# A change to a kernel

A Trainium2 kernel in Tile for eight cores. Each change is traced through the code before it is run; then its result is given, and at the end why.

## The inputs

From the reference program:

~~~python
D_MODEL = 1024
BATCH = 1
SEQ = 1024
DEPTH = 1
CTX_LEN = 256
GRID_W = 64
D_RNN = 1024
N_LRU_BLOCKS = 16
LRU_BLOCK = D_RNN // N_LRU_BLOCKS
CONV_W = 4
LRU_C = 8.0
N_HEADS = 16
HEAD_DIM = 64
D_NA = N_HEADS * HEAD_DIM
WIN_R = 8
WIN_C = 16
QBLK_C = 16
KBLK_C = 32
ROPE_BASE = 10000.0
N_EXPERTS = 16
D_EXPERT = 2048
EC_CAPACITY = 2
IN_SIZES = (D_RNN, D_RNN, D_NA, D_NA, D_NA, D_MODEL, D_MODEL)
N_IN = sum(IN_SIZES)
EPS = 1e-6
NEG_INF = -1e30
kernel_name = 'hybrid_rglru_natten_ecmoe_dit_layer'
_drawn_inputs = setup_float32
def setup_float32(seed: int = 0) -> dict:
    key = jax.random.key(0)
    ks = jax.random.split(key, 24)
    f32 = jnp.float32
    def nrm(k, shape, fan_in):
        return jax.random.normal(k, shape, f32) * (fan_in ** -0.5)
    def small(k, shape):
        return 0.02 * jax.random.normal(k, shape, f32)
    u = jax.random.uniform(ks[14], (DEPTH, 2, D_RNN), f32, minval=0.9, maxval=0.999)
    p = u ** (1.0 / LRU_C)
    lam = jnp.log(p) - jnp.log1p(-p)
    return {
        'x': jax.random.normal(ks[0], (BATCH, SEQ, D_MODEL), f32),
        'c': jax.random.normal(ks[1], (BATCH, D_MODEL), f32),
        'ctx': jax.random.normal(ks[2], (BATCH, CTX_LEN, D_MODEL), f32),
        'c_ctx': jax.random.normal(ks[3], (D_MODEL,), f32),
        'w_mod': nrm(ks[4], (DEPTH, D_MODEL, 6 * D_MODEL), D_MODEL),
        'b_mod': small(ks[5], (DEPTH, 6 * D_MODEL)),
        'w_in': nrm(ks[6], (DEPTH, D_MODEL, N_IN), D_MODEL),
        'b_in': small(ks[7], (DEPTH, N_IN)),
        'conv_w': nrm(ks[8], (DEPTH, CONV_W, D_RNN), CONV_W),
        'conv_b': small(ks[9], (DEPTH, D_RNN)),
        'lru_wa': nrm(ks[10], (DEPTH, 2, N_LRU_BLOCKS, LRU_BLOCK, LRU_BLOCK), LRU_BLOCK),
        'lru_ba': small(ks[11], (DEPTH, 2, D_RNN)),
        'lru_wi': nrm(ks[12], (DEPTH, 2, N_LRU_BLOCKS, LRU_BLOCK, LRU_BLOCK), LRU_BLOCK),
        'lru_bi': small(ks[13], (DEPTH, 2, D_RNN)),
        'lru_lambda': lam,
        'na_rpb': 0.1 * jax.random.normal(ks[15], (DEPTH, N_HEADS, 2 * WIN_R - 1, 2 * WIN_C - 1), f32),
        'w_proj_rnn': nrm(ks[16], (DEPTH, D_RNN, D_MODEL), D_RNN),
        'w_proj_na': nrm(ks[17], (DEPTH, D_NA, D_MODEL), D_NA),
        'w_out': nrm(ks[18], (DEPTH, D_MODEL, D_MODEL), D_MODEL),
        'w_router': nrm(ks[19], (DEPTH, D_MODEL, N_EXPERTS), D_MODEL),
        'w_exp_gate': nrm(ks[20], (DEPTH, N_EXPERTS, D_MODEL, D_EXPERT), D_MODEL),
        'w_exp_up': nrm(ks[21], (DEPTH, N_EXPERTS, D_MODEL, D_EXPERT), D_MODEL),
        'w_exp_down': nrm(ks[22], (DEPTH, N_EXPERTS, D_EXPERT, D_MODEL), D_EXPERT),
        'final_norm': 1.0 + small(ks[23], (D_MODEL,)),
    }
def setup_float32(seed=0):
    import zlib
    import numpy as np
    out = dict(_drawn_inputs(seed))
    spreads = {}
    factors = {'lru_ba': 22.211, 'lru_bi': 8.0, 'na_rpb': 23.407, 'final_norm': 8.725}
    for name, (base, spread) in spreads.items():
        noise = np.random.default_rng([zlib.crc32(name.encode()), seed]).standard_normal(out[name].shape)
        drawn = base * np.exp(spread * noise) if base else spread * noise
        out[name] = __import__('jax').numpy.asarray(drawn.astype(out[name].dtype))
    for name, factor in factors.items():
        out[name] = (out[name] * factor).astype(out[name].dtype)
    return out
def setup_inputs():
    return {k: jnp.asarray(v).astype(jnp.bfloat16) for k, v in setup_float32(0).items()}
~~~

## The kernel

This version passes the check below. Parts that the changes do not touch are left out, as marked.

~~~python
from contextlib import ExitStack
import ml_dtypes
import numpy as np
import concourse.bass as bass
from concourse import mybir
from concourse.kernels.custom_comms.mesh import (
    tile_mesh_allgather_device,
    tile_mesh_alltoall_device,
    tile_mesh_reducescatter_device,
)
F32 = mybir.dt.float32
BF16 = mybir.dt.bfloat16
# ... lines 13 to 16 left out
KS = (0, 8, 24, 32)
# ... lines 18 to 34 left out
def _tables():
    bf = ml_dtypes.bfloat16
    ident = np.eye(128, dtype=np.float32)
# ... lines 38 to 52 left out
    trig = np.concatenate([np.cos(ang), np.sin(ang)], axis=1).astype(bf)
# ... lines 54 to 58 left out
    for half in range(2):
        rr = r + 8 * half
        krr = kr + 4 * half
        rs = np.clip(rr - 4, 0, 8)
        rok = (krr[None, :] >= rs[:, None]) & (krr[None, :] < rs[:, None] + 8)
        for ty, j in ((0, 0), (1, 1), (2, 3)):
            cc = 16 * j + c
            cs = np.clip(cc - 8, 0, 48)
            kc = KS[j] + kk
            cok = (kc[None, :] >= cs[:, None]) & (kc[None, :] < cs[:, None] + 16)
            ok = rok[:, None, :, None] & cok[None, :, None, :]
            mask[:, half, ty] = np.where(ok, 0.0, -1e30).reshape(128, 12, 32)
    fcst = np.zeros((128, 1153), np.float32)
    fcst[:, 0:128] = ident
    fcst[:, 128:1152] = np.arange(1024)[None, :]
    fcst[:, 1152] = np.arange(128)
    return cst, trig, mask.reshape(128, 6 * 384).astype(bf), fcst
def kernel(tc, ins, outs):
    nc = tc.nc
    V, S, G, T, SP = nc.vector, nc.scalar, nc.gpsimd, nc.tensor, nc.sync
    pid = nc.partition_id()
# ... lines 80 to 84 left out
    identf_d = nc.inline_tensor(identf_np, name="identf_tab")
    rpb_d = nc.dram_tensor("rpb_pad", [1, 1088], BF16)
    tw_d = nc.dram_tensor("tw_scr", [16, 3 * 38 * 32], BF16)
    xg_d = nc.dram_tensor("xg_scr", [1024, 1024], BF16)
    def dump(name, ap):
        if DBG is not None:
            d = nc.dram_tensor("dbg_" + name, list(ap.shape), ap.dtype)
            SP.dma_start(d[:], ap)
    def mms(out_ap, pairs):
        n = len(pairs)
        for i, (l, r) in enumerate(pairs):
            T.matmul(out_ap, lhsT=l, rhs=r, start=(i == 0), stop=(i == n - 1))
    with (
# ... lines 98 to 103 stand in the diff
        def psM(shape, dt=F32, name="psM"):
            return PS.tile(shape, dt, name=name, tag="mm", bufs=3)
        def ps1(shape, dt=F32, name="ps1"):
            return PS.tile(shape, dt, name=name, tag="sm", bufs=1)
        def flat(ap):
            return ap.rearrange("p a b -> p (a b)")
        cnt = [0]
        def at(kb, shape, dt=BF16, name="t", bufs=None):
            cnt[0] += 1
            kw = {} if bufs is None else {"bufs": bufs, "tag": name}
            nm = f"{name}_{cnt[0]}" if bufs is None else name
            return M.tile(shape, dt, name=nm, offset=int(kb * 1024), **kw)
        SLOTS = [8 * i for i in range(8)] + [98 + 8 * i for i in range(5)] + [64 + 8 * i for i in range(4)]
# ... lines 117 to 119 left out
        ident = cst[:, 0:128]
        rotm = cst[:, 128:256]
        tri = cst[:, 256:384]
        prm = K.tile([128, 24], F32, name="prm")
# ... lines 124 to 132 left out
        if True:
# ... lines 134 to 136 left out
            win = at(84, [128, 8, 7, 128], name="win")
            xT = at(64, [128, 8, 1024], name="xT")
            cT = at(80, [128, 8, 256], name="cT")
            xraw = [at(98 + 2 * i, [128, 1024], name="xraw") for i in range(10)]
            wm = at(126, [128, 8, 6, 128], name="wm")
            wmv = ins["w_mod"][0].rearrange("(p j) (s n) -> p j s n", j=8, s=6)
            SP.dma_start(out=ccb[:, :, 0], in_=ins["c"][0].rearrange("(p j) -> p j", j=8))
            S.dma_start(out=ccb[:, :, 1], in_=ins["c_ctx"][:].rearrange("(p j) -> p j", j=8))
            for s in range(2):
                SP.dma_start(out=wm[:, :, s, :], in_=wmv[:, :, s, bass.ds(pid * 128, 128)])
            S.dma_start(
                out=prmm[:],
# ... lines 149 to 157 stand in the diff
            )
            G.dma_start(out=prmb[:, 7:11], in_=ins["conv_w"][0].rearrange("k p -> p k"))
            G.dma_start(out=prmb[:, 11:12], in_=ins["conv_b"][0].rearrange("(p o) -> p o", o=1))
            G.dma_start(out=prmb[:, 12:14], in_=ins["lru_ba"][0].rearrange("k p -> p k"))
            G.dma_start(out=prmb[:, 14:16], in_=ins["lru_bi"][0].rearrange("k p -> p k"))
            G.dma_start(out=prmb[:, 16:18], in_=ins["lru_lambda"][0].rearrange("k p -> p k"))
# ... lines 164 to 186 stand in the diff
                for hh in range(2):
                    wt[nm, hh] = slot(len(wt))
                    SP.dma_start(out=wt[nm, hh][:], in_=ins[nm][0].rearrange("(j p) n -> p j n", p=128)[:, :, 512 * hh:512 * hh + 512])
            SP.dma_start(out=wrt[:], in_=ins["w_router"][0].rearrange("(j p) e -> p j e", p=128))
            echunks = {}
            def eload(key, t_):
                e, part, a, b = key
                if part == "d":
                    src = ins["w_exp_down"][0, e].rearrange("(k p) d -> p k d", p=128)[:, 8 * b:8 * b + 8, 512 * a:512 * a + 512]
                else:
                    nm = "w_exp_gate" if part == "g" else "w_exp_up"
                    src = ins[nm][0, e].rearrange("(j p) f -> p j f", p=128)[:, :, 512 * a:512 * a + 512]
                SP.dma_start(out=t_[:], in_=src)
                echunks[key] = t_
            order = []
            for e in range(2):
                for q_ in range(4):
                    order += [(e, "g", q_, 0), (e, "u", q_, 0)]
                for dh in range(2):
                    order += [(e, "d", dh, 0), (e, "d", dh, 1)]
            CSLOT = [6, 7] + list(range(8, 17)) + list(range(0, 6)) + [6, 7] + list(range(8, 13))
            def loadc(lo, hi, tok=None):
                for n in range(lo, hi):
                    t_ = slot(CSLOT[n])
                    if tok is not None:
                        G.tensor_copy(out=t_[0:1, 0, 0:1], in_=tok)
                    eload(order[n], t_)
            loadc(0, 2)
            cth = K.tile([128, 16], F32, name="cth")
            ccf = ccb[:].rearrange("p j v -> p (j v)")
            S.activation(out=cth[:], in_=ccf, func=AF.Tanh, scale=0.5)
            V.scalar_tensor_tensor(out=cth[:], in0=cth[:], scalar=1.0, in1=ccf, op0=ALU.add, op1=ALU.mult)
            cs = K.tile([128, 8, 2], BF16, name="cs")
            V.tensor_scalar(out=cs[:].rearrange("p j v -> p (j v)"), in0=cth[:], scalar1=0.5, scalar2=None, op0=ALU.mult)
            V.tensor_copy(out=prm2[:], in_=prmm[:])
            mine1 = K.tile([128, 4], F32, name="mine1")
            pm = ps1([128, 4], name="pm")
            for s in range(2):
                mms(pm[:, 2 * s:2 * s + 2], [(wm[:, j, s, :], cs[:, j, :]) for j in range(8)])
            for s in range(2):
                S.activation(out=mine1[:, 2 * s:2 * s + 2], in_=pm[:, 2 * s:2 * s + 2], func=AF.Identity, bias=prm2[:, s:s + 1])
            tile_mesh_allgather_device(tc, mod1[:], mine1[:], "R p f -> S p R f", replica_groups=GROUPS)
# ... lines 229 to 236 stand in the diff
                    S.activation(out=junk[:], in_=xraw[i][:], func=AF.Square, accum_out=ss[:, i:i + 1])
                else:
                    V.tensor_tensor_reduce(
                        out=junk[:], in0=xraw[i][:], in1=xraw[i][:], scale=1.0, scalar=0.0,
                        op0=ALU.mult, op1=ALU.add, accum_out=ss[:, i:i + 1],
                    )
            def norm(i):
                if i % 2 == 0:
                    S.activation(out=sd[:, i:i + 2], in_=ss[:, i:i + 2], func=AF.Sqrt, scale=1.0 / 1024, bias=epst[:])
                    V.reciprocal(out=rs[:, i:i + 2], in_=sd[:, i:i + 2])
                xh = at(122, [128, 1024], name="xh", bufs=2)
                V.tensor_scalar(out=xh[:], in0=xraw[i][:], scalar1=rs[:, i:i + 1], scalar2=None, op0=ALU.mult)
                pt = psM([128, 8, 128], BF16, name="pt")
                for j in range(8):
                    T.transpose(pt[:, j, :], xh[:, j * 128:(j + 1) * 128], ident)
                dst = xT[:, :, i * 128:(i + 1) * 128] if i < 8 else cT[:, :, (i - 8) * 128:(i - 7) * 128]
                if i % 2 == 0:
                    V.tensor_copy(out=dst, in_=pt[:])
                else:
                    S.copy(out=dst, in_=pt[:])
            stat(0)
            stat(1)
            for g in range(5):
                if g < 4:
                    stat(2 * g + 2)
                    stat(2 * g + 3)
                norm(2 * g)
                norm(2 * g + 1)
            V.tensor_scalar(out=mod1[:, :, 2:4], in0=mod1[:, :, 2:4], scalar1=1.0, scalar2=None, op0=ALU.add)
            for j in range(8):
# ... lines 267 to 418 stand in the diff
            for b in range(2):
                T.transpose(pt[:, b, :], vcT[:, 128 * b:128 * b + 128], ident)
            S.copy(out=vcb[:], in_=pt[:])
            for rb in range(4):
                pt = psM([128, 4, 128], BF16, name="ptv")
# ... lines 424 to 436 stand in the diff
                tg = at(166, [128, 512], name="tg", bufs=1)
                S.activation(out=tg[:], in_=p[:], func=AF.Tanh, scale=0.5, bias=hbg[:, gi:gi + 1])
                G.tensor_scalar(
                    out=sg[:, 4 * c:4 * c + 4, 128 * gi:128 * gi + 128], in0=tg[:].rearrange("p (a b) -> p a b", b=128),
                    scalar1=0.5, scalar2=0.5, op0=ALU.mult, op1=ALU.add,
                )
            def scan(d):
                a_, th, o = gts[d, 2], gts[d, 3], gts[d, 0]
                if d == 0:
                    V.tensor_tensor_scan(out=o[:], data0=a_[:], data1=th[:], initial=0.0, op0=ALU.mult, op1=ALU.add)
                else:
                    V.tensor_tensor_scan(out=o[:, ::-1], data0=a_[:, ::-1], data1=th[:, ::-1], initial=0.0, op0=ALU.mult, op1=ALU.add)
            def yrnn_out():
                hs = gts[0, 2]
                G.tensor_tensor(out=hs[:, 0:1024], in0=gts[0, 0][:, 256:1280], in1=gts[1, 0][:, 0:1024], op=ALU.add)
                V.tensor_tensor(out=flat(yrnn[:]), in0=hs[:, 0:1024], in1=ygl[:], op=ALU.mult)
                tile_mesh_alltoall_device(tc, yrT[:], yrnn[:], replica_groups=GROUPS)
            st = {}
            def stA(it):
                half, j, h = it // 8, (it // 2) % 4, it % 2
                qv = qz[h][:, half, j].rearrange("p r c -> p (r c)")
                kv = kTr[:, 4 * half:4 * half + 12, KS[j]:KS[j] + 32]
                bt = bias[:, half, TY[j] * 2 + h, :]
                sc = psS("sc")
                T.matmul(sc[:, 0, 0:320], lhsT=qv, rhs=kv[:, 0:10, :], start=True, stop=False)
                T.matmul(sc[:, 1, 64:320], lhsT=qv, rhs=kcT[:], start=True, stop=True)
                T.matmul(sc[:, 1, 0:64], lhsT=qv, rhs=kv[:, 10:12, :], start=True, stop=False)
                T.matmul(sc[:, 0, 0:320], lhsT=ident, rhs=bt[:, 0:320], start=False, stop=True)
                T.matmul(sc[:, 1, 0:64], lhsT=ident, rhs=bt[:, 320:384], start=False, stop=True)
                nm = K.tile([128, 1], F32, name="nm", tag="nm", bufs=4)
                V.tensor_reduce(out=nm[:], in_=sc[:, :, 0:320], axis=AX.XY, op=ALU.max, negate=True)
                P = at(158, [128, 640], name="P", bufs=3)
                sm = K.tile([128, 1], F32, name="sm", tag="sm", bufs=4)
                S.activation(out=P[:].rearrange("p (a b) -> p a b", a=2), in_=sc[:, :, 0:320], func=AF.Exp, bias=nm[:], accum_out=sm[:])
                st[it] = [P, sm, None]
            def stB(it):
                P, sm, _ = st[it]
                pt = psM([128, 640], BF16, name="ptp")
# ... lines 475 to 481 stand in the diff
                st[it][2] = PT
            def stC(it):
                half, j, h = it // 8, (it // 2) % 4, it % 2
                _, sm, PT = st[it]
                ri = K.tile([128, 1], F32, name="ri", tag="ri", bufs=4)
                V.reciprocal(out=ri[:], in_=sm[:])
                if h == 0:
                    st["osb"] = at(157.5, [128, 128], name="osb", bufs=2)
                    st["po"] = ps1([128, 2, 64], name="po")
                osb, po = st["osb"], st["po"]
                pr = []
                for b in range(5):
                    vv = vb[:, half + b, j, 64 * h:64 * h + 64] if b < 3 else vcb[:, b - 3, 64 * h:64 * h + 64]
                    pr.append((PT[:, 128 * b:128 * b + 128], vv))
                mms(po[:, h], pr)
                V.tensor_scalar(out=osb[:, 64 * h:64 * h + 64], in0=po[:, h], scalar1=ri[:], scalar2=None, op0=ALU.mult)
                if h == 1:
                    pt = psM([128, 128], BF16, name="pto")
                    T.transpose(pt[:], osb[:], ident)
                    V.tensor_copy(out=ynr[:, 8 * half:8 * half + 8, 16 * j:16 * j + 16], in_=pt[:].rearrange("p (r c) -> p r c", c=16)[:, ::-1, ::-1])
            extra = {
                1: lambda: scan(0), 2: lambda: gate(0, 0), 3: lambda: scan(1), 4: lambda: gate(0, 1), 5: yrnn_out,
                7: lambda: gate(1, 0), 9: lambda: gate(1, 1), 10: lambda: loadc(2, 7),
                11: lambda: tile_mesh_alltoall_device(tc, sgT[:], sg[:], replica_groups=GROUPS),
            }
            for it in range(18):
                if it < 16:
                    stA(it)
                if 1 <= it <= 16:
                    stB(it - 1)
                if it >= 2:
                    stC(it - 2)
                if it in extra:
                    extra[it]()
            tile_mesh_alltoall_device(tc, ynT[:], yna[:], replica_groups=GROUPS)
        if True:
# ... lines 518 to 521 left out
            iota_p = identf[:, 1152:1153]
            SP.dma_start(out=xown[:], in_=ins["x"][0, bass.ds(pid * 128, 128), :])
            loadc(7, 11, ynT[0:1, 0, 0:1])
            SP.dma_start(out=identf[:], in_=identf_d[:])
            SP.dma_start(out=fnb[:], in_=ins["final_norm"][:].partition_broadcast(128))
# ... lines 527 to 530 left out
            for dst, s in ((g1b, 0), (g2b, 3)):
                pb = psS("pb")
                for r in range(8):
                    T.matmul(flat(pb[:])[:, 128 * r:128 * r + 128], lhsT=mod2b[:, r, s:s + 1].broadcast_to([128, 128]), rhs=ident, start=True, stop=True)
# ... lines 535 to 589 left out
            V.tensor_tensor(out=lg[:], in0=pl[:], in1=brt[:], op=ALU.add)
# ... lines 591 to 594 left out
            S.activation(out=ex[:], in_=lg[:], func=AF.Exp, bias=lm[:], accum_out=es[:])
# ... lines 596 to 598 left out
            V.tensor_scalar(out=flat(aff[:]), in0=ex[:], scalar1=er[:], scalar2=None, op0=ALU.mult)
            af = K.tile([128, 8, 2], F32, name="af")
            tile_mesh_alltoall_device(tc, af[:], aff[:], replica_groups=GROUPS)
            tile_mesh_allgather_device(tc, xg_d[:].rearrange("(r p) f -> r p f", p=128), xh[:], "R p f -> S R p f", replica_groups=GROUPS)
            loadc(11, 13, af[0:1, 0, 0:1])
            xeT = [at(159 + 2 * e, [128, 8, 128], name=f"xeT{e}") for e in range(2)]
            GT = at(163, [128, 2, 1024], name="GT")
# ... lines 606 to 610 left out
            abt, rkt = {}, {}
            def bcast(e):
                pb = psS("pabc")
                for r in range(8):
                    T.matmul(flat(pb[:])[:, 128 * r:128 * r + 128], lhsT=af[:, r, e:e + 1].broadcast_to([128, 128]), rhs=identf[:, 0:128], start=True, stop=True)
                ab = at(181, [128, 1024], F32, name="abc")
                S.copy(out=ab[:], in_=flat(pb[:]))
                abt[e] = ab
                rkt[e] = psS("rank")
            def compare(e, i):
                ab, rk = abt[e], rkt[e]
                C = at(185, [128, 1024], name="C", bufs=3)
                q_ = at(191, [128, 128], name="Q", bufs=2)
                a_i = af[:, i, e:e + 1]
                if i < 7:
                    V.tensor_scalar(out=C[:, 128 * (i + 1):], in0=ab[:, 128 * (i + 1):], scalar1=a_i, scalar2=None, op0=ALU.is_le)
                V.tensor_scalar(out=C[:, 0:128 * (i + 1)], in0=ab[:, 0:128 * (i + 1)], scalar1=a_i, scalar2=None, op0=ALU.is_lt)
                V.scalar_tensor_tensor(out=q_[:], in0=ab[:, 128 * i:128 * i + 128], scalar=a_i, in1=tri, op0=ALU.is_equal, op1=ALU.mult)
                def qmm():
                    T.matmul(flat(rk[:])[:, 128 * i:128 * i + 128], lhsT=ones[:], rhs=q_[:], start=False, stop=False)
                if i > 0:
                    qmm()
                for hh in range(2):
                    T.matmul(rk[:, hh, :], lhsT=ones[:], rhs=C[:, 512 * hh:512 * hh + 512], start=(i == 0), stop=(i == 7))
                if i == 0:
                    qmm()
            def pick(e):
                ab, rk = abt[e], rkt[e]
                dum = at(185, [128, 1024], name="C", bufs=3)
                V.scalar_tensor_tensor(out=dum[:], in0=flat(rk[:]), scalar=iota_p, in1=iota_t, op0=ALU.is_equal, op1=ALU.mult, accum_out=idxf[:, e:e + 1])
# ... lines 641 to 648 stand in the diff
                    T.transpose(pt[:, j, :], xe[:, 128 * j:128 * j + 128], ident)
                for j in range(8):
                    if j % 2 == 0:
                        S.activation(out=xeT[e][:, j, :], in_=pt[:, j, :], func=AF.Identity, scale=mod2[:, j, 2:3], bias=mod2[:, j, 1:2])
                    else:
                        V.tensor_scalar(out=xeT[e][:, j, :], in0=pt[:, j, :], scalar1=mod2[:, j, 2:3], scalar2=mod2[:, j, 1:2], op0=ALU.mult, op1=ALU.add)
            def ffn(e, q_, hid):
                pg = psM([128, 512], name="pg")
                pu = psM([128, 512], name="pu")
                for (pp, w) in ((pg, echunks[e, "g", q_, 0]), (pu, echunks[e, "u", q_, 0])):
                    for f in range(4):
                        mms(pp[:, 128 * f:128 * f + 128], [(w[:, j, 128 * f:128 * f + 128], xeT[e][:, j, :]) for j in range(8)])
                sl = at(175, [128, 512], F32, name="f5", bufs=3)
                S.activation(out=sl[:], in_=pg[:], func=AF.Silu)
                V.tensor_tensor(out=flat(hid[:, 4 * q_:4 * q_ + 4, :]), in0=pu[:], in1=sl[:], op=ALU.mult)
            def down(e, hh, hid):
                pd = psM([128, 512], name="pd")
                mms(pd[:], [(hid[:, k, :], echunks[e, "d", hh, k // 8][:, k % 8, :]) for k in range(16)])
                V.tensor_tensor(out=ye[:, e, 512 * hh:512 * hh + 512], in0=pd[:], in1=g2b[:, 512 * hh:512 * hh + 512], op=ALU.mult)
            def combine(hh):
                for i in range(8):
                    pc = psM([128, 512], name="pc")
                    mms(pc[:], [(GT[:, e, 128 * i:128 * i + 128], ye[:, e, 512 * hh:512 * hh + 512]) for e in range(2)])
                    if i % 2 == 0:
                        S.copy(out=mo[hh][:, i, :], in_=pc[:])
                    else:
                        V.tensor_copy(out=mo[hh][:, i, :], in_=pc[:])
                tile_mesh_reducescatter_device(tc, mred[hh][:], mo[hh][:], "R p S n -> S p n", replica_groups=GROUPS)
            bcast(0)
# ... lines 678 to 695 stand in the diff
            hid = at(167, [128, 16, 128], name="hid")
            for q_ in range(4):
                ffn(1, q_, hid)
            for hh in range(2):
                down(1, hh, hid)
                combine(hh)
            x2 = g1b
            for hh in range(2):
                hs_ = slice(512 * hh, 512 * hh + 512)
                V.tensor_tensor(out=x2[:, hs_], in0=x1[:, hs_], in1=mred[hh][:], op=ALU.add)
                half_sq(x2, hh, 2)
            r3 = rms_scale(2, "n3")
            fin = at(171, [128, 1024], name="fin")
            V.scalar_tensor_tensor(out=fin[:], in0=x2[:], scalar=r3[:], in1=fnb[:], op0=ALU.mult, op1=ALU.mult)
            fall = at(80, [128, 8, 1024], name="fall")
            tile_mesh_allgather_device(tc, fall[:], fin[:], "R p f -> S p R f", replica_groups=GROUPS)
            SP.dma_start(out=out[0].rearrange("(r p) d -> p r d", p=128), in_=fall[:])
~~~

## The check

Each version is built for the chip and then run in the instruction-level simulator with its race detector on. The run must end, and the outputs must be finite and agree with the reference within bounds. A version can fail by a data race, a semaphore race, a deadlock, NaN or inf, wrong values, a read of memory that it has not written, or a refusal by the build. The simulator fills memory that was never written with NaN and refuses most reads of bytes that still belong to an earlier tile. Tile gives a tile its slot at its first write; tiles of one tag take their slots in the order in which the code first writes them, while other ready work may be reordered; a deadlock over slots is found when the kernel is built.

## Change 1, to the kernel above

~~~diff
--- before.py
+++ after.py
@@ -98,6 +98,7 @@
         tc.sbuf_pool(name="keep", bufs=1) as K,
         tc.sbuf_pool(name="map", bufs=1) as M,
         tc.psum_pool(name="ps", bufs=1) as PS,
+        tc.manual_schedule(),
     ):
         def psS(name="psS"):
             return PS.tile([128, 2, 512], F32, name=name, tag="S", bufs=2)
@@ -149,9 +150,29 @@
                 in_=ins["b_mod"][0].rearrange("(s n) -> n s", s=6)[bass.ds(pid * 128, 128), :],
             )
             SP.dma_start(out=cst[:], in_=cst_d[:])
-            for i in range(10):
+            lw = at(142, [128, 4, 128], name="lw")
+            V.memset(lw[:], 0.0)
+            zrow = at(157.5, [1, 1088], name="zrow")
+            tw = at(159.75, [16, 3, 38, 32], name="tw")
+            V.memset(zrow[:], 0.0)
+            V.memset(tw[:, :, 0:4, :], 0.0)
+            V.memset(tw[:, :, 34:38, :], 0.0)
+            qz = [at(180 + 2 * h, [128, 2, 4, 8, 16], name=f"qz{h}") for h in range(2)]
+            V.memset(qz[0][64:128], 0.0)
+            V.memset(qz[1][0:64], 0.0)
+            epst = K.tile([128, 1], F32, name="epst")
+            V.memset(epst[:], 1e-6)
+            def xload(i):
                 src = ins["x"][0, i * 128:(i + 1) * 128, :] if i < 8 else ins["ctx"][0, (i - 8) * 128:(i - 7) * 128, :]
                 SP.dma_start(out=xraw[i][:], in_=src)
+            xload(0)
+            xload(1)
+            SP.dma_start(out=zrow[:, 64:64 + 930], in_=ins["na_rpb"][0].rearrange("(o h) r c -> o (h r c)", o=1))
+            for i in range(2, 8):
+                xload(i)
+            SP.dma_start(out=rpb_d[:], in_=zrow[:])
+            for i in range(8, 10):
+                xload(i)
             G.dma_start(
                 out=prmb[:, 0:7],
                 in_=ins["b_in"][0].rearrange("(s n) -> n s", s=7)[bass.ds(pid * 128, 128), :],
@@ -164,23 +185,33 @@
             winv = ins["w_in"][0].rearrange("(j p) (s n) -> p j s n", p=128, s=7)
             def wload(s):
                 SP.dma_start(out=win[:, :, s, :], in_=winv[:, :, s, bass.ds(pid * 128, 128)])
-            lw = at(142, [128, 4, 128], name="lw")
-            V.memset(lw[:], 0.0)
             wload(1)
             for g in range(2):
                 ps_ = slice(64 * g, 64 * g + 64)
                 SP.dma_start(out=lw[ps_, 0:2, 64 * g:64 * g + 64], in_=ins["lru_wa"][0, :, g].rearrange("d i j -> i d j"))
                 SP.dma_start(out=lw[ps_, 2:4, 64 * g:64 * g + 64], in_=ins["lru_wi"][0, :, g].rearrange("d i j -> i d j"))
-            for s in (3, 2):
-                wload(s)
+            wload(3)
+            for ty in range(3):
+                src = bass.AP(rpb_d, 64 + (0, -8, -16)[ty], [[1, 16], [31, 30], [1, 32]])
+                SP.dma_start(out=tw[:, ty, 4:34, :], in_=src)
+            for s in range(2, 6):
+                SP.dma_start(out=wm[:, :, s, :], in_=wmv[:, :, s, bass.ds(pid * 128, 128)])
+            wload(2)
             trig = at(138, [128, 2048], name="trig")
             SP.dma_start(out=trig[:], in_=trig_d[:])
+            SP.dma_start(out=tw_d[:], in_=tw[:].rearrange("p t h k -> p (t h k)"))
             wload(4)
-            for s in range(2, 6):
-                SP.dma_start(out=wm[:, :, s, :], in_=wmv[:, :, s, bass.ds(pid * 128, 128)])
             maskt = at(153, [128, 2, 3, 384], name="maskt")
             SP.dma_start(out=maskt[:].rearrange("p a b c -> p (a b c)"), in_=mask_d[:])
-            for s in (0, 5, 6):
+            wload(0)
+            bias = at(144, [128, 2, 6, 384], name="bias")
+            for half in range(2):
+                for ty in range(3):
+                    off = 1216 * ty + 32 * (4 if half == 0 else 0)
+                    for h in range(2):
+                        src = bass.AP(tw_d, off + 480 * h, [[32, 8], [3648, 16], [1, 384]])
+                        SP.dma_start(out=bias[:, half, 2 * ty + h, :], in_=src)
+            for s in (5, 6):
                 wload(s)
             wt = {}
             for nm in ("w_proj_rnn", "w_proj_na", "w_out"):
@@ -229,8 +260,6 @@
             ss = K.tile([128, 10], F32, name="ss")
             rs = K.tile([128, 10], F32, name="rs")
             sd = K.tile([128, 10], F32, name="sd")
-            epst = K.tile([128, 1], F32, name="epst")
-            V.memset(epst[:], 1e-6)
             def stat(i):
                 junk = at(118, [128, 1024], name="junk", bufs=2)
                 if i % 2 == 0:
@@ -267,152 +296,149 @@
                 V.tensor_scalar(out=xT[:, j, :], in0=xT[:, j, :], scalar1=mod1[:, j, 2:3], scalar2=mod1[:, j, 0:1], op0=ALU.mult, op1=ALU.add)
                 S.activation(out=cT[:, j, :], in_=cT[:, j, :], func=AF.Identity, scale=mod1[:, j, 3:4], bias=mod1[:, j, 1:2])
             V.tensor_copy(out=prm[:, 0:18], in_=prmb[:, 0:18])
+            def zmm(ps_ap, s, src, c0, n):
+                mms(ps_ap, [(win[:, j, s, :], src[:, j, c0:c0 + n]) for j in range(8)])
+            hb = K.tile([128, 4], F32, name="hb")
+            sp4 = K.tile([128, 2], F32, name="sp4")
+            nsp4 = K.tile([128, 2], F32, name="nsp4")
+            bq = K.tile([128, 1], F32, name="bq")
+            dg = at(143, [128, 4, 128], name="dg")
+            S.activation(out=sp4[:], in_=prm[:, 16:18], func=AF.Softplus, scale=-1.0)
+            V.tensor_scalar(out=hb[:], in0=prm[:, 12:16], scalar1=0.5, scalar2=None, op0=ALU.mult)
+            V.tensor_scalar(out=bq[:], in0=prm[:, 2:3], scalar1=0.125, scalar2=None, op0=ALU.mult)
+            for k in range(4):
+                V.tensor_scalar(out=dg[:, k, :], in0=ident, scalar1=prm[:, 7 + k:8 + k], scalar2=None, op0=ALU.mult)
+            xrm = at(98, [128, 1028], name="xrm")
+            xrc = at(100.5, [128, 260], name="xrc")
+            xc = at(101.5, [128, 1536], name="xc")
+            for t_, n in ((xrm, 1024), (xrc, 256)):
+                V.memset(t_[:, 0:2], 0.0)
+                V.memset(t_[:, n + 2:n + 4], 0.0)
+            kT = at(184, [128, 1024], name="kT")
+            kcT = at(186, [128, 256], name="kcT")
+            vT = at(173, [128, 1024], name="vT")
+            vcT = at(175, [128, 256], name="vcT")
+            yna = at(191, [128, 8, 128], name="yna")
+            ynr = flat(yna[:]).rearrange("p (r c) -> p r c", c=64)
+            kTr = kT[:].rearrange("p (r c) -> p r c", c=64)
+            sg = at(187, [128, 8, 256], name="sg")
+            hbg = K.tile([128, 2], F32, name="hbg")
+            V.tensor_scalar(out=hbg[:], in0=prm[:, 5:7], scalar1=0.5, scalar2=None, op0=ALU.mult)
+            yrnn = at(193, [128, 8, 128], name="yrnn")
+            gts = {}
+            def zev(s, src, c0, n, dst, scale=None, bias_=None):
+                p = psM([128, n], name="pz")
+                zmm(p[:], s, src, c0, n)
+                kw = {} if scale is None else {"scale": scale}
+                S.activation(out=dst, in_=p[:], func=AF.Identity, bias=prm[:, s:s + 1] if bias_ is None else bias_, **kw)
+            def qk_a(which, c):
+                nat = at(167, [128, 512], name="nat", bufs=2)
+                if which == 0:
+                    zev(2, xT, 512 * c, 512, nat[:], 0.125, bq[:])
+                else:
+                    zev(3, xT, 512 * c, 512, nat[:])
+                return nat
+            def qk_b(which, c, nat):
+                m1 = at(169, [128, 512], name="m1", bufs=2)
+                m2 = at(171, [128, 512], name="m2", bufs=2)
+                cs_ = slice(512 * c, 512 * c + 512)
+                p2 = psM([128, 512], name="prot")
+                T.matmul(p2[:], lhsT=rotm, rhs=nat[:], start=True, stop=True)
+                V.tensor_tensor(out=m1[:], in0=nat[:], in1=trig[:, cs_], op=ALU.mult)
+                V.tensor_tensor(out=m2[:], in0=p2[:], in1=trig[:, 1024 + 512 * c:1536 + 512 * c], op=ALU.mult)
+                if which == 0:
+                    for h in range(2):
+                        hp = slice(64 * h, 64 * h + 64)
+                        V.tensor_tensor(
+                            out=qz[h][hp, c, :, ::-1, ::-1], in0=m1[hp].rearrange("p (r j c) -> p j r c", j=4, c=16),
+                            in1=m2[hp].rearrange("p (r j c) -> p j r c", j=4, c=16), op=ALU.add,
+                        )
+                else:
+                    V.tensor_tensor(out=kT[:, cs_], in0=m1[:], in1=m2[:], op=ALU.add)
+            def conv(src, s0, d0, n):
+                p = psM([128, n], name="pconv")
+                mms(p[:], [(dg[:, k, :], src[:, s0 + k:s0 + k + n]) for k in range(4)])
+                V.tensor_scalar(out=xc[:, d0:d0 + n], in0=p[:], scalar1=prm[:, 11:12], scalar2=None, op0=ALU.add)
+            def lgate(gi, d):
+                g_ = at((110, 105)[gi], [128, 1280], F32 if gi == 0 else BF16, name=f"gt{gi}", bufs=2)
+                p = psS("pgate")
+                p2 = psM([128, 256], name="pgate2")
+                for c in range(2):
+                    T.matmul(p[:, c, :], lhsT=lw[:, gi * 2 + d, :], rhs=xc[:, 256 * d + 512 * c:256 * d + 512 * c + 512], start=True, stop=True)
+                T.matmul(p2[:], lhsT=lw[:, gi * 2 + d, :], rhs=xc[:, 256 * d + 1024:256 * d + 1280], start=True, stop=True)
+                S.activation(out=g_[:, 0:1024], in_=flat(p[:]), func=AF.Tanh, scale=0.5, bias=hb[:, gi * 2 + d:gi * 2 + d + 1])
+                S.activation(out=g_[:, 1024:1280], in_=p2[:], func=AF.Tanh, scale=0.5, bias=hb[:, gi * 2 + d:gi * 2 + d + 1])
+                gts[d, gi] = g_
+            def coef(d):
+                a_ = at(120, [128, 1280], F32, name="a_", bufs=2)
+                th = at(130, [128, 1280], name="th", bufs=2)
+                S.activation(out=a_[:], in_=gts[d, 0][:], func=AF.Exp, scale=nsp4[:, d:d + 1], bias=nsp4[:, d:d + 1])
+                S.activation(out=th[:], in_=gts[d, 0][:], func=AF.Tanh, scale=sp4[:, d:d + 1], bias=sp4[:, d:d + 1])
+                G.tensor_tensor(out=gts[d, 0][:], in0=a_[:], in1=a_[:], op=ALU.mult)
+                gts[d, 2], gts[d, 3] = a_, th
+            def igate(d):
+                V.scalar_tensor_tensor(out=gts[d, 1][:], in0=gts[d, 1][:], scalar=1.0, in1=xc[:, 256 * d:256 * d + 1280], op0=ALU.add, op1=ALU.mult)
+            zev(1, xT, 0, 512, xrm[:, 2:514])
+            zev(1, xT, 512, 512, xrm[:, 514:1026])
+            zev(1, cT, 0, 256, xrc[:, 2:258])
+            V.tensor_scalar(out=nsp4[:], in0=sp4[:], scalar1=-4.0, scalar2=None, op0=ALU.mult)
+            V.tensor_scalar(out=sp4[:], in0=sp4[:], scalar1=4.0, scalar2=None, op0=ALU.mult)
+            nat = qk_a(1, 0)
+            conv(xrc, 0, 0, 256)
+            conv(xrm, 0, 256, 512)
+            conv(xrm, 512, 768, 512)
+            V.tensor_copy(out=xc[:, 1280:1536], in_=xc[:, 0:256])
+            zev(3, cT, 0, 256, kcT[:])
+            qk_b(1, 0, nat)
+            lgate(0, 0)
+            lgate(1, 0)
+            nat = qk_a(1, 1)
+            coef(0)
+            igate(0)
+            qk_b(1, 1, nat)
+            lgate(0, 1)
+            lgate(1, 1)
+            nat = qk_a(0, 0)
+            coef(1)
+            igate(1)
+            qk_b(0, 0, nat)
+            nat = qk_a(0, 1)
+            for d in range(2):
+                V.scalar_tensor_tensor(out=gts[d, 3][:], in0=gts[d, 0][:], scalar=1.0, in1=gts[d, 3][:], op0=ALU.add, op1=ALU.mult)
+            zev(4, xT, 0, 512, vT[:, 0:512])
+            qk_b(0, 1, nat)
+            zev(4, xT, 512, 512, vT[:, 512:1024])
+            zev(4, cT, 0, 256, vcT[:])
+            vTr = vT[:].rearrange("p (r c) -> p r c", c=64)
+            vw = at(176, [128, 4, 512], name="vw")
+            for rh in range(2):
+                for j in range(4):
+                    G.tensor_copy(
+                        out=vw[:, j, 256 * rh:256 * rh + 256].rearrange("p (r c) -> p r c", c=32),
+                        in_=vTr[:, 8 * rh:8 * rh + 8, KS[j]:KS[j] + 32],
+                    )
+            for d in range(2):
+                S.activation(out=gts[d, 3][:], in_=gts[d, 3][:], func=AF.Sqrt, scale=0.25, bias=0.0)
+            ygl = at(136, [128, 1024], name="ygl")
+            p = psS("pyg")
+            for c in range(2):
+                zmm(p[:, c, :], 0, xT, 512 * c, 512)
+            S.activation(out=ygl[:], in_=flat(p[:]), func=AF.Gelu_apprx_tanh, bias=prm[:, 0:1])
+            for half in range(2):
+                for ty in range(3):
+                    V.tensor_tensor(
+                        out=bias[:, half, ty * 2:ty * 2 + 2, :], in0=bias[:, half, ty * 2:ty * 2 + 2, :],
+                        in1=maskt[:, half, ty:ty + 1, :].broadcast_to([128, 2, 384]), op=ALU.add,
+                    )
             mine2 = K.tile([128, 4], F32, name="mine2")
             pm2 = ps1([128, 4], name="pm2")
             for q_, s in enumerate((2, 3, 4, 5)):
                 mms(pm2[:, q_:q_ + 1], [(wm[:, j, s, :], cs[:, j, 0:1]) for j in range(8)])
             V.tensor_tensor(out=mine2[:], in0=pm2[:], in1=prm2[:, 2:6], op=ALU.add)
             V.tensor_scalar(out=mine2[:, 2:3], in0=mine2[:, 2:3], scalar1=1.0, scalar2=None, op0=ALU.add)
-            zrow = at(157.5, [1, 1088], name="zrow")
-            G.memset(zrow[:], 0.0)
-            G.dma_start(out=zrow[:, 64:64 + 930], in_=ins["na_rpb"][0].rearrange("(o h) r c -> o (h r c)", o=1))
-            G.dma_start(out=rpb_d[:], in_=zrow[:])
-            tw = at(159.75, [16, 3, 38, 32], name="tw")
-            G.memset(tw[:, :, 0:4, :], 0.0)
-            G.memset(tw[:, :, 34:38, :], 0.0)
-            for ty in range(3):
-                src = bass.AP(rpb_d, 64 + (0, -8, -16)[ty], [[1, 16], [31, 30], [1, 32]])
-                G.dma_start(out=tw[:, ty, 4:34, :], in_=src)
-            G.dma_start(out=tw_d[:], in_=tw[:].rearrange("p t h k -> p (t h k)"))
-            bias = at(144, [128, 2, 6, 384], name="bias")
-            for half in range(2):
-                for ty in range(3):
-                    off = 1216 * ty + 32 * (4 if half == 0 else 0)
-                    for h in range(2):
-                        src = bass.AP(tw_d, off + 480 * h, [[32, 8], [3648, 16], [1, 384]])
-                        G.dma_start(out=bias[:, half, 2 * ty + h, :], in_=src)
             tile_mesh_allgather_device(tc, mod2[:], mine2[:], "R p f -> S p R f", replica_groups=GROUPS)
-            for half in range(2):
-                for ty in range(3):
-                    for h in range(2):
-                        G.tensor_tensor(
-                            out=bias[:, half, ty * 2 + h, :], in0=bias[:, half, ty * 2 + h, :],
-                            in1=maskt[:, half, ty, :], op=ALU.add,
-                        )
-            def zmm(ps_ap, s, src, c0, n):
-                mms(ps_ap, [(win[:, j, s, :], src[:, j, c0:c0 + n]) for j in range(8)])
-            hb = K.tile([128, 4], F32, name="hb")
-            V.tensor_scalar(out=hb[:], in0=prm[:, 12:16], scalar1=0.5, scalar2=None, op0=ALU.mult)
-            sp4 = K.tile([128, 2], F32, name="sp4")
-            nsp4 = K.tile([128, 2], F32, name="nsp4")
-            S.activation(out=sp4[:], in_=prm[:, 16:18], func=AF.Softplus, scale=-1.0)
-            V.tensor_scalar(out=nsp4[:], in0=sp4[:], scalar1=-4.0, scalar2=None, op0=ALU.mult)
-            V.tensor_scalar(out=sp4[:], in0=sp4[:], scalar1=4.0, scalar2=None, op0=ALU.mult)
-            dg = at(143, [128, 4, 128], name="dg")
-            for k in range(4):
-                V.tensor_scalar(out=dg[:, k, :], in0=ident, scalar1=prm[:, 7 + k:8 + k], scalar2=None, op0=ALU.mult)
-            bq = K.tile([128, 1], F32, name="bq")
-            V.tensor_scalar(out=bq[:], in0=prm[:, 2:3], scalar1=0.125, scalar2=None, op0=ALU.mult)
-            xrm = at(98, [128, 1028], name="xrm")
-            xrc = at(100.5, [128, 260], name="xrc")
-            for t_, n in ((xrm, 1024), (xrc, 256)):
-                V.memset(t_[:, 0:2], 0.0)
-                V.memset(t_[:, n + 2:n + 4], 0.0)
-            xc = at(101.5, [128, 1536], name="xc")
-            qz = [at(180 + 2 * h, [128, 2, 4, 8, 16], name=f"qz{h}") for h in range(2)]
-            kT = at(184, [128, 1024], name="kT")
-            kcT = at(186, [128, 256], name="kcT")
-            V.memset(qz[0][64:128], 0.0)
-            V.memset(qz[1][0:64], 0.0)
-            vT = at(173, [128, 1024], name="vT")
-            vcT = at(175, [128, 256], name="vcT")
-            def qk(which, c):
-                nat = at(167, [128, 512], name="nat", bufs=2)
-                m1 = at(169, [128, 512], name="m1", bufs=2)
-                m2 = at(171, [128, 512], name="m2", bufs=2)
-                cs_ = slice(512 * c, 512 * c + 512)
-                p = psM([128, 512])
-                zmm(p[:], 2 + which, xT, 512 * c, 512)
-                if which == 0:
-                    S.activation(out=nat[:], in_=p[:], func=AF.Identity, scale=0.125, bias=bq[:])
-                else:
-                    S.activation(out=nat[:], in_=p[:], func=AF.Identity, bias=prm[:, 3:4])
-                def rest():
-                    p2 = psM([128, 512])
-                    T.matmul(p2[:], lhsT=rotm, rhs=nat[:], start=True, stop=True)
-                    G.tensor_tensor(out=m1[:], in0=nat[:], in1=trig[:, cs_], op=ALU.mult)
-                    V.tensor_tensor(out=m2[:], in0=p2[:], in1=trig[:, 1024 + 512 * c:1536 + 512 * c], op=ALU.mult)
-                    if which == 0:
-                        for h in range(2):
-                            hp = slice(64 * h, 64 * h + 64)
-                            V.tensor_tensor(
-                                out=qz[h][hp, c, :, ::-1, ::-1], in0=m1[hp].rearrange("p (r j c) -> p j r c", j=4, c=16),
-                                in1=m2[hp].rearrange("p (r j c) -> p j r c", j=4, c=16), op=ALU.add,
-                            )
-                    else:
-                        V.tensor_tensor(out=kT[:, cs_], in0=m1[:], in1=m2[:], op=ALU.add)
-                return rest
-            for c in range(2):
-                p = psM([128, 512])
-                zmm(p[:], 1, xT, 512 * c, 512)
-                S.activation(out=xrm[:, 2 + 512 * c:514 + 512 * c], in_=p[:], func=AF.Identity, bias=prm[:, 1:2])
-            p = psM([128, 256])
-            zmm(p[:], 1, cT, 0, 256)
-            S.activation(out=xrc[:, 2:258], in_=p[:], func=AF.Identity, bias=prm[:, 1:2])
-            rk0 = qk(1, 0)
-            for (src, s0, d0, n) in ((xrc, 0, 0, 256), (xrm, 0, 256, 512), (xrm, 512, 768, 512)):
-                p = psM([128, 512])
-                mms(p[:, 0:n], [(dg[:, k, :], src[:, s0 + k:s0 + k + n]) for k in range(4)])
-                V.tensor_scalar(out=xc[:, d0:d0 + n], in0=p[:, 0:n], scalar1=prm[:, 11:12], scalar2=None, op0=ALU.add)
-            V.tensor_copy(out=xc[:, 1280:1536], in_=xc[:, 0:256])
-            rk0()
-            gts = {}
-            for d in range(2):
-                rk = qk(1, 1) if d == 0 else qk(0, 0)
-                for gi in range(2):
-                    g_ = at((110, 105)[gi], [128, 1280], F32 if gi == 0 else BF16, name=f"gt{gi}", bufs=2)
-                    p = psS("pgate")
-                    for c in range(2):
-                        T.matmul(p[:, c, :], lhsT=lw[:, gi * 2 + d, :], rhs=xc[:, 256 * d + 512 * c:256 * d + 512 * c + 512], start=True, stop=True)
-                    S.activation(out=g_[:, 0:1024], in_=flat(p[:]), func=AF.Tanh, scale=0.5, bias=hb[:, gi * 2 + d:gi * 2 + d + 1])
-                    p = psM([128, 256])
-                    T.matmul(p[:], lhsT=lw[:, gi * 2 + d, :], rhs=xc[:, 256 * d + 1024:256 * d + 1280], start=True, stop=True)
-                    S.activation(out=g_[:, 1024:1280], in_=p[:], func=AF.Tanh, scale=0.5, bias=hb[:, gi * 2 + d:gi * 2 + d + 1])
-                    gts[d, gi] = g_
-                rk()
-                a_ = at(120, [128, 1280], F32, name="a_", bufs=2)
-                th = at(130, [128, 1280], name="th", bufs=2)
-                S.activation(out=a_[:], in_=gts[d, 0][:], func=AF.Exp, scale=nsp4[:, d:d + 1], bias=nsp4[:, d:d + 1])
-                S.activation(out=th[:], in_=gts[d, 0][:], func=AF.Tanh, scale=sp4[:, d:d + 1], bias=sp4[:, d:d + 1])
-                G.tensor_tensor(out=gts[d, 0][:], in0=a_[:], in1=a_[:], op=ALU.mult)
-                V.scalar_tensor_tensor(out=gts[d, 1][:], in0=gts[d, 1][:], scalar=1.0, in1=xc[:, 256 * d:256 * d + 1280], op0=ALU.add, op1=ALU.mult)
-                gts[d, 2], gts[d, 3] = a_, th
-            rq = qk(0, 1)
-            rq()
-            for d in range(2):
-                th = gts[d, 3]
-                V.scalar_tensor_tensor(out=th[:], in0=gts[d, 0][:], scalar=1.0, in1=th[:], op0=ALU.add, op1=ALU.mult)
-            for c in range(2):
-                p = psM([128, 512])
-                zmm(p[:], 4, xT, 512 * c, 512)
-                S.activation(out=vT[:, 512 * c:512 * c + 512], in_=p[:], func=AF.Identity, bias=prm[:, 4:5])
-            for s, dst in ((3, kcT), (4, vcT)):
-                p = psM([128, 256])
-                zmm(p[:], s, cT, 0, 256)
-                S.activation(out=dst[:], in_=p[:], func=AF.Identity, bias=prm[:, s:s + 1])
-            for d in range(2):
-                S.activation(out=gts[d, 3][:], in_=gts[d, 3][:], func=AF.Sqrt, scale=0.25, bias=0.0)
-            vTr = vT[:].rearrange("p (r c) -> p r c", c=64)
-            vw = at(176, [128, 4, 512], name="vw")
-            for j in range(4):
-                G.tensor_copy(out=vw[:, j].rearrange("p (r c) -> p r c", c=32), in_=vTr[:, :, KS[j]:KS[j] + 32])
             for d in range(2):
                 V.tensor_tensor(out=gts[d, 3][:], in0=gts[d, 3][:], in1=gts[d, 1][:], op=ALU.mult)
-            ygl = at(136, [128, 1024], name="ygl")
-            p = psS("pyg")
-            for c in range(2):
-                zmm(p[:, c, :], 0, xT, 512 * c, 512)
-            S.activation(out=ygl[:], in_=flat(p[:]), func=AF.Gelu_apprx_tanh, bias=prm[:, 0:1])
             vb = at(153, [128, 4, 4, 128], name="vb")
             vcb = at(157, [128, 2, 128], name="vcb")
             pt = psM([128, 2, 128], BF16, name="ptc")
@@ -424,13 +450,6 @@
                 for j in range(4):
                     T.transpose(pt[:, j, :], vw[:, j, 128 * rb:128 * rb + 128], ident)
                 S.copy(out=vb[:, rb], in_=pt[:])
-            yna = at(191, [128, 8, 128], name="yna")
-            ynr = flat(yna[:]).rearrange("p (r c) -> p r c", c=64)
-            kTr = kT[:].rearrange("p (r c) -> p r c", c=64)
-            sg = at(187, [128, 8, 256], name="sg")
-            hbg = K.tile([128, 2], F32, name="hbg")
-            V.tensor_scalar(out=hbg[:], in0=prm[:, 5:7], scalar1=0.5, scalar2=None, op0=ALU.mult)
-            yrnn = at(193, [128, 8, 128], name="yrnn")
             def gate(gi, c):
                 p = psM([128, 512])
                 zmm(p[:], 5 + gi, xT, 512 * c, 512)
@@ -475,7 +494,7 @@
                 for b in range(5):
                     T.transpose(pt[:, 128 * b:128 * b + 128], P[:, 128 * b:128 * b + 128], ident)
                 PT = at(161.75, [128, 640], name="PT", bufs=3)
-                if it % 2 == 0:
+                if it % 4 == 0:
                     V.tensor_copy(out=PT[:], in_=pt[:])
                 else:
                     S.copy(out=PT[:], in_=pt[:])
@@ -641,8 +660,9 @@
                 V.tensor_copy(out=idxu[e][:], in_=idxf[:, e:e + 1])
                 xe = at(192, [128, 1024], name="xe")
                 G.indirect_dma_start(xe[:], None, xg_d[:], bass.IndirectOffsetOnAxis(ap=idxu[e][:], axis=0))
-                V.scalar_tensor_tensor(out=GT[:, e], in0=flat(rk[:]), scalar=iota_p, in1=ab[:], op0=ALU.is_equal, op1=ALU.mult)
                 return xe
+            def gates_of(e):
+                V.scalar_tensor_tensor(out=GT[:, e], in0=flat(rkt[e][:]), scalar=iota_p, in1=abt[e][:], op0=ALU.is_equal, op1=ALU.mult)
             def dispatch(e, xe):
                 pt = psM([128, 8, 128], BF16, name="ptxe")
                 for j in range(8):
@@ -678,18 +698,20 @@
             for i in range(8):
                 compare(0, i)
             xe0 = pick(0)
+            gates_of(0)
             loadc(13, 17, xe0[0:1, 0:1])
             dispatch(0, xe0)
             hid = at(167, [128, 16, 128], name="hid")
             bcast(1)
             for q_ in range(4):
                 ffn(0, q_, hid)
-                loadc(17 + 2 * q_, min(19 + 2 * q_, 24))
                 if q_ < 3:
                     for i in range(3 * q_, min(8, 3 * q_ + 3)):
                         compare(1, i)
                 else:
                     xe1 = pick(1)
+                    gates_of(1)
+                    loadc(17, 24, xe1[0:1, 0:1])
             down(0, 0, hid)
             dispatch(1, xe1)
             down(0, 1, hid)
~~~

### Trace

1. The diff, hunk by hunk.
 - Context list: `tc.manual_schedule()` is added.
 - Early loads: `lw`, `zrow`, `tw`, `qz`, `epst` and their memsets move up to V. The `x`/`ctx` loads become `xload`, with `na_rpb` and `rpb_d` DMAs between them on SP.
 - Weight loads: the `tw` loads, the `tw_d` store and the twelve `bias` loads move from G to SP. `wm` slices 2..5 are loaded after `tw`.
 - `epst` is deleted at its old place.
 - Main body: helpers `zev`, `qk_a`, `qk_b`, `conv`, `lgate`, `coef`, `igate`. The context lines of `mine2`/`pm2` now follow all of that work. Bias addition moves from G to V. `vw` is filled in eight copies.
 - `yna`, `sg`, `hbg`, `yrnn` move up.
 - `stB`: V takes the `PT` copy only for `it % 4 == 0`.
 - `pick` is split, giving `gates_of`. `loadc(17, 24, ...)` is issued once, after `pick(1)`.

2. Byte map of the moved early tiles, in KiB. `trig` 138 + 4 = 142. `lw` 142..143. `dg` 143..144. `bias` is 2*6*384*2 = 9216 B, so 144..153. `maskt` is 4608 B, 153..157.5. `zrow` is 2176 B, 157.5..159.625. `tw` is 3*38*32*2 = 7296 B, 159.75..166.875. `nat` starts at 167, `vw` covers 176..180 and `qz` 180..184. None of these overlap one another, so moving the memsets earlier takes no bytes from a neighbour.

3. Does the rpb chain still have its bytes before each read? V clears `zrow`, SP writes columns 64..993 of it, SP stores 1088 values to `rpb_d`, the three `tw` loads read `rpb_d`, and `tw` rows 0..3 and 34..37 come from the two memsets. The last `tw` load starts at 64-16 = 48 and reaches 48 + 15 + 29*31 + 31 = 993, inside 1088. `tw_d` is stored before the `bias` loads. The Trainium skill's DMA page says that two DMAs on one queue are not ordered without a completion wait. These DMAs go through tiles and DRAM tensors whose accesses Tile tracks, so the waits come from there. No fault in this chain.

4. `epst` and `prm`: `epst` is set on V before `norm` reads it. `prm[:, 0:18]` is copied before `sp4`, `hb`, `bq` and `dg`. `nsp4` is made from `sp4` before `sp4` is scaled by 4, and both come before `coef(0)`. `conv` fills `xc` 0..1279 and then 1280..1535 is copied; `lgate(0,0)` reads 0..1279 and `lgate(0,1)` reads 256..1535. All have writers.

5. The moved read of `wm`. Its tile is `wm = at(126, [128, 8, 6, 128], name="wm")`, bf16: 8*6*128*2 = 12288 B, so 126..138 KiB. Slices 0 and 1 are read early by `pm`. Slices 2..5 are read by `mms(pm2[:, q_:q_ + 1], [(wm[:, j, s, :], cs[:, j, 0:1]) for j in range(8)])`. Which tiles are first written inside 126..138 before that line now?
 - `th = at(130, [128, 1280], name="th", bufs=2)`: 2560 B each, slots 130..132.5 and 132.5..135.
 - `a_ = at(120, [128, 1280], F32, name="a_", bufs=2)`: 5120 B each, so 120..125 and 125..130; the second covers 126..130 of `wm`.
 - `ygl = at(136, [128, 1024], name="ygl")`: 136..138.
 In the old order `pm2` came straight after the `prm` copy, ahead of all three. In the new order `coef(0)`, `coef(1)` and the `ygl` activation come first and the `pm2` matmuls after them.

6. Could `wm` be given up before `th` needs it? A tile's release depends on all its accessors, and the last accessors of `wm` are the `pm2` matmuls on T. So the first write of `th` in `coef(0)`, `S.activation(out=th[:], in_=gts[d, 0][:], func=AF.Tanh, ...)`, must wait for those matmuls.

7. Could T reach `pm2` while S stands at `th`? S runs its queue in order. Before `pm2`, T must issue, among others, `qk_b(1, 1, nat)`. Its `nat` comes from `qk_a(1, 1)`, whose S activation stands before `coef(0)`, so that one goes through. Next T issues `lgate(0, 1)` and `lgate(1, 1)`: S evacuations of these stand after `coef(0)`. `qk_a(0, 0)` follows, and `qk_b(0, 0, nat)` has the matmul with `rhs=nat[:]`, where `nat` is written by an S activation behind the stuck `th`. T cannot pass it, since T runs in order too. Hence: `th` waits for `pm2`; `pm2` is behind the `qk_b(0, 0)` matmul; that waits for `nat`; `nat` is behind `th` on S. The circle closes.

8. Could the scheduler go round it by hoisting the `pm2` matmuls? They need only `wm`, `cs` and the `sm` PSUM slot, so a reordering scheduler could run them early. `tc.manual_schedule()` is added in this same diff; by its name it keeps the written order, and the hand-interleaved body (`qk_a` split from `qk_b`) is written for that. The lines of the builder are not printed, so this rests on the name. In the written order, the `th` slot is requested while `wm` has readers still to come, which is a slot deadlock seen at build.

9. Were ownership not enforced, `pm2` would instead read `th`, `a_` and `ygl` bytes as weights. No reading leaves `mod2` right unless `pm2` is hoisted.

10. Remaining places. `maskt` is read on V before `vb` (153..157) and `vcb` (157..157.5) are written, in order. `maskt[:, half, ty:ty + 1, :].broadcast_to([128, 2, 384])` matches `bias`'s two rows. V and S read PSUM in `qk_b` and `zev`; G reads only SBUF in the `vw` copies. `stB` keeps one writer for `PT`. `gates_of(0)` reads `rkt[0]` and `abt[0]` before `bcast(1)` replaces the dictionary's next entries, and frees rank's `S` slot before rank 1 is written.

11. `loadc(17, 24, ...)`: indices 17..23 use slots 6, 7, 8..12, which hold chunks 0, 1, 2..6 of expert 0 (gate and up, quarters 0 to 3). All were read by `ffn(0, 0)` to `ffn(0, 3)`, written before this call. Chunks 17..19 are read by `ffn(1, 2)` and `ffn(1, 3)`, later. This one closes.

12. Weighing: one fault is found, the 126..138 KiB region asked for by `th`, `a_` and `ygl` ahead of the last reads of `wm`. In written order it is certain, and it is met while the kernel is built, before any value is computed. The forecast is a deadlock over slots; a read of another tile's data would be the next candidate.

Verdict before the run: it deadlocks (chance of passing: 7 in 100).

### Result

The version deadlocked.

~~~text
concourse.bass_interp.DeadlockException: Deadlock detected!
Tile th_569 (needed by I-571, InstActivation from kernel.py::376) is waiting for a slot of tag 'th' (without tag= or offset=, a tile's tag is its name) of pool 'map' (bufs=2); live tiles on the bytes of that tag's free slots: wm_14_139.
If tiles on the same bytes must be live at the same time, give one of them other bytes, for example with offset= or a larger ring window.
Core 0, ins I-572, InstTensorTensor from kernel.py::377 deadlocked waiting for instruction I-571, InstActivation from kernel.py::376 to complete in instruction I-572
Core 0, ins I-587, InstActivation from kernel.py::369 deadlocked waiting for instruction I-571, InstActivation from kernel.py::376 to start in instruction I-587
Core 0, ins I-588, InstActivation from kernel.py::370 deadlocked waiting for instruction I-587, InstActivation from kernel.py::369 to start in instruction I-588
Core 0, ins I-595, InstActivation from kernel.py::369 deadlocked waiting for instruction I-588, InstActivation from kernel.py::370 to start in instruction I-595
Core 0, ins I-596, InstActivation from kernel.py::370 deadlocked waiting for instruction I-595, InstActivation from kernel.py::369 to start in instruction I-596
Core 0, ins I-607, InstActivation from kernel.py::333 deadlocked waiting for instruction I-596, InstActivation from kernel.py::370 to start in instruction I-607
Core 0, ins I-610, InstActivation from kernel.py::375 deadlocked waiting for instruction I-588, InstActivation from kernel.py::370 to complete in instruction I-610
Core 0, ins I-610, InstActivation from kernel.py::375 deadlocked waiting for instruction I-587, InstActivation from kernel.py::369 to complete in instruction I-610
Core 0, ins I-610, InstActivation from kernel.py::375 deadlocked waiting for instruction I-607, InstActivation from kernel.py::333 to start in instruction I-610
Core 0, ins I-611, InstActivation from kernel.py::376 deadlocked waiting for instruction I
~~~

## Trying a fix

Steps 5 to 7 found this: `th_569` is `th` in `coef(0)`, I-571 its Tanh activation, and `wm_14_139` the `wm` tile on 126..138 KiB. A repair must put the `pm2` matmuls before `coef(0)`, ahead of `th`, the second `a_` and `ygl`; moving those tiles would take more bytes.

~~~diff
--- before.py
+++ after.py
@@ -394,4 +394,10 @@
             lgate(1, 0)
             nat = qk_a(1, 1)
+            mine2 = K.tile([128, 4], F32, name="mine2")
+            pm2 = ps1([128, 4], name="pm2")
+            for q_, s in enumerate((2, 3, 4, 5)):
+                mms(pm2[:, q_:q_ + 1], [(wm[:, j, s, :], cs[:, j, 0:1]) for j in range(8)])
+            V.tensor_tensor(out=mine2[:], in0=pm2[:], in1=prm2[:, 2:6], op=ALU.add)
+            V.tensor_scalar(out=mine2[:, 2:3], in0=mine2[:, 2:3], scalar1=1.0, scalar2=None, op0=ALU.add)
             coef(0)
             igate(0)
@@ -431,10 +437,4 @@
                         in1=maskt[:, half, ty:ty + 1, :].broadcast_to([128, 2, 384]), op=ALU.add,
                     )
-            mine2 = K.tile([128, 4], F32, name="mine2")
-            pm2 = ps1([128, 4], name="pm2")
-            for q_, s in enumerate((2, 3, 4, 5)):
-                mms(pm2[:, q_:q_ + 1], [(wm[:, j, s, :], cs[:, j, 0:1]) for j in range(8)])
-            V.tensor_tensor(out=mine2[:], in0=pm2[:], in1=prm2[:, 2:6], op=ALU.add)
-            V.tensor_scalar(out=mine2[:, 2:3], in0=mine2[:, 2:3], scalar1=1.0, scalar2=None, op0=ALU.add)
             tile_mesh_allgather_device(tc, mod2[:], mine2[:], "R p f -> S p R f", replica_groups=GROUPS)
             for d in range(2):
~~~

The last reads of `wm` now need only its loads, `cs` and the `sm` PSUM slot, whose earlier tile `pm` was read by S long before. So `th`, the second `a_` and `ygl` can take 126..138 KiB in written order. The all-gather keeps its place, and no tile is added or grown. The remaining risk is a second slot circle in the left-out lines that the first deadlock hid; the printed rings show none, so a pass is likely. Chance of passing: 82 in 100.

The patched version passed the check.

The pass bears the cause out: with the `pm2` matmuls before `coef(0)`, T reaches the last reads of `wm` without waiting for `th`. The patched version was not run on a chip. "A repair must put the `pm2` matmuls before `coef(0)`" is too strict: T needs only to reach them before a wait that hangs on `th`, and giving `th`, `a_` and `ygl` other free bytes would also break the circle. It cures the fault, giving up only the late place of `pm2`, so T now awaits `wm` slices 2..5 sooner. "now need only its loads, `cs` and the `sm` PSUM slot" leaves out T's order: they also follow T's earlier work. "would take more bytes" is false: moved tiles need other bytes.

## Why change 1 failed

The rule is Tile's, and the message shows it at work: bytes pass to a new tile only after every accessor of the earlier one. In a written order with queues that run in order, those accessors must be reachable without the new tile. The original kernel wrote `pm2` right after the `prm` copy, before `th`, `a_` or `ygl`, and had no `tc.manual_schedule()`.

On a chip. The build stops while the instructions are being ordered, so no program exists and nothing reaches a chip.

The trace in hindsight. The forecast was right. Steps 5 to 7 decided it.

Step 11 is false where it says slots 6, 7, 8..12 held "gate and up, quarters 0 to 3": chunks 0..6 are gate and up of quarters 0 to 2 plus gate of quarter 3. Up of quarter 3 is chunk 7, in slot 13. The step's conclusion stands.

Step 8 rested on the name `tc.manual_schedule()`; the result settles that the `pm2` matmuls were not hoisted. Step 9 is a hypothetical, not run. The trace named no second fault, and the patched version showed none.

To carry over. When a change moves a tile's last read later in a kernel with fixed offsets and a written order, list every tile first written on those bytes before that read, and check whether the reading engine can reach it without an engine waiting on one of them.
